# A change to a kernel

A Trainium2 kernel in raw Bass. Each change is traced through the code before it is run; then its result is given, and at the end why.

## The inputs

From the reference program:

~~~python
D_MODEL = 1024
BATCH = 1
SEQ = 256
DEPTH = 2
DEC_BATCH = 8
DEC_SEQ = 8
PAST_LEN = 256
PAGE_SIZE = 128
N_EVEN = (DEPTH + 1) // 2
N_ODD = DEPTH // 2
MOBA_HEADS = 8
MOBA_HEAD_DIM = 64
MOBA_BLOCK = 256
MOBA_TOPK = 3
QUERY_BLOCK = 128
ROPE_THETA = 10000.0
HG_HEADS = 4
HG_DK = 128
HG_DV = 128
HG_CHUNK = 64
LRU_WIDTH = D_MODEL
LRU_HEADS = 4
LRU_BLOCK = LRU_WIDTH // LRU_HEADS
CONV_WIDTH = 4
LRU_C = 8.0
N_GROUPS = 4
EXPERTS_PER_GROUP = 4
N_EXPERTS = N_GROUPS * EXPERTS_PER_GROUP
EXPERT_TOPK = 2
EXPERT_FF = D_MODEL // 2
NORM_EPS = 1e-6
MOBA_WIDTH = MOBA_HEADS * MOBA_HEAD_DIM
HG_KEY_WIDTH = HG_HEADS * HG_DK
HG_VAL_WIDTH = HG_HEADS * HG_DV
EVEN_SPLITS = (MOBA_WIDTH, 2 * MOBA_WIDTH, 3 * MOBA_WIDTH,
               3 * MOBA_WIDTH + HG_KEY_WIDTH,
               3 * MOBA_WIDTH + 2 * HG_KEY_WIDTH,
               3 * MOBA_WIDTH + 2 * HG_KEY_WIDTH + HG_VAL_WIDTH)
EVEN_IN_WIDTH = 3 * MOBA_WIDTH + 2 * HG_KEY_WIDTH + 2 * HG_VAL_WIDTH
~~~

The reference program's inputs, by name, type and shape:

~~~text
x_prompt: float32 [1, 256, 1024]
x_sample: float32 [8, 8, 1024]
c_prompt: float32 [1, 1024]
c_sample: float32 [8, 1024]
cache_k: float32 [1, 20, 128, 8, 64]
cache_v: float32 [1, 20, 128, 8, 64]
state_hgrn: float32 [1, 8, 4, 128, 128]
state_conv: float32 [1, 8, 3, 1024]
state_lru: float32 [1, 8, 1024]
page_table: int32 [8, 2]
ada_w: float32 [2, 1024, 6144]
ada_b: float32 [2, 6144]
norm_mix: float32 [2, 1024]
norm_ffn: float32 [2, 1024]
norm_final: float32 [1024]
w_in_even: float32 [1, 1024, 3584]
w_out_even: float32 [1, 1024, 1024]
hg_lower_bounds: float32 [2, 512]
hg_norm_w: float32 [1, 128]
w_in_odd: float32 [1, 1024, 2048]
conv_w: float32 [1, 4, 1024]
conv_b: float32 [1, 1024]
lru_wa: float32 [1, 4, 256, 256]
lru_ba: float32 [1, 1024]
lru_wx: float32 [1, 4, 256, 256]
lru_bx: float32 [1, 1024]
lru_lambda: float32 [1, 1024]
w_out_odd: float32 [1, 1024, 1024]
router_group_w: float32 [2, 1024, 4]
router_group_b: float32 [2, 4]
router_expert_w: float32 [2, 1024, 16]
router_expert_b: float32 [2, 16]
moe_w1: float32 [2, 16, 1024, 512]
moe_w3: float32 [2, 16, 1024, 512]
moe_w2: float32 [2, 16, 512, 1024]
~~~

## The kernel

This version passes the check below. Parts that the changes do not touch are left out, as marked.

~~~python
import itertools
from contextlib import ExitStack
import numpy as np
import concourse.bass as bass
from concourse import mybir
P = 128
D = 1024
DT = D // P
NP_TOK, NS_SEQ, S_LEN = 256, 8, 8
NS_TOK = NS_SEQ * S_LEN
T = NP_TOK + NS_TOK
NSEQ = 1 + NS_SEQ
TT = 3
TROWS = (128, 128, 64)
HEADS, DH = 8, 64
# ... lines 16 to 26 left out
CONV = 4
# ... lines 28 to 36 left out
PIECE = 4096
RING = 4
# ... lines 39 to 45 left out
AT_EVEN_OUT = AT_BESIDE + BESIDE
N_F, N_Q, N_I, N_G, N_QKV, N_TURN, N_MAIN = 0, 4, 8, 11, 15, 24, 30
KEYS = (2, 0, 1)
ADA_STEPS = (2, 2, 2, 2, 2, 2, 2, 2, 2, 1, 1, 0, 0)
ADA_ROW = {2: 1, 4: 2, 6: 3, 8: 4, 10: 5}
ADA_EV = {2: 1, 4: 2, 6: 3, 8: 4}
# ... lines 52 to 59 stand in the diff
C_NMIX = C_ADAB + 96
C_NFFN = C_NMIX + 16
C_NFIN = C_NFFN + 16
C_LB = C_NFIN + 8
C_HGW = C_LB + 8
C_CONVW = C_HGW + 1
C_CONVB = C_CONVW + 32
C_BA = C_CONVB + 8
C_BX = C_BA + 8
C_LAM = C_BX + 8
N_COLS = C_LAM + 8
# ... lines 71 to 89 left out
        self.eng, self.sem, self.n, self.it, self.per = eng, sem, 0, None, 0
# ... lines 91 to 99 left out
def build(nc, I, O):
    ctx = ExitStack()
    with ctx:
        sems = {}
        def sem(name):
            if name not in sems:
                sems[name] = ctx.enter_context(nc.semaphore(name))
            return sems[name]
        def sb(name, *shape, dt=F32):
            return ctx.enter_context(nc.sbuf_tensor(name, list(shape), dt))
        ring = [sb(f"ring{s}", P, PIECE) for s in range(RING)]
        wada = [r[:, :].rearrange("p (k c n) -> p k c n", k=2, c=4) for r in ring]
        w8 = [r[:, :].rearrange("p (k n) -> p k n", k=8) for r in ring]
        wab = [r[:, :].rearrange("p (e k n) -> p e k n", e=2, k=4) for r in ring]
        wab2 = [r[:, :].rearrange("p (e f n) -> p e f n", e=2, f=2) for r in ring]
        hT = sb("hT", P, DT, T)
        uT = sb("uT", P, DT, T)
        tmp = sb("tmp", P, DT, T)
        const = sb("const", P, N_CONST)
        cols = sb("cols", P, N_COLS)
        ones = sb("ones", P, P)
        cT = sb("cT", P, DT, CW)
        mods = sb("mods", P, 2, 48, NSEQ)
        gain = sb("gain", P, 4, DT, NSEQ)
        stat = sb("stat", P, 64)
        rstd = sb("rstd", P, T)
        rw = sb("rw", P, 2, DT, 20)
        rb = sb("rb", 1, 2, 20)
# ... lines 128 to 134 stand in the diff
        sadd = sb("sadd", P, 2, NS_TOK)
        def carve(at, *shape):
            n = int(np.prod(shape))
            assert at + n <= SCR, (at, n)
            v = scr[:, at:at + n]
            if len(shape) == 1:
                return v
            names = "abcd"[:len(shape)]
            return v.rearrange(f"p ({' '.join(names)}) -> p {' '.join(names)}",
                               **{c: s for c, s in zip(names, shape)})
# ... lines 145 to 155 left out
        S_END = carve(0, NSEQ, HG, P)
        ktok = tmp[:, :, :].rearrange("p m t -> p (m t)")[:, 0:1536].rearrange("p (t n) -> p t n", t=TT)
        S_MID = tmp[:, :, :].rearrange("p m t -> p (m t)")[:, 1536:2048].rearrange("p (h n) -> p h n", h=HG)
# ... lines 159 to 170 left out
        mixT = tmp
        mrows = [x.rearrange("p m t -> p (m t)")[:, 0:512] for x in (uT[:, 0:2, :], uT[:, 2:4, :])]
# ... lines 173 to 175 left out
        gT = carve(0, DT, T)
        recP = carve(2560, DT, NP_TOK + 3)
        recS = carve(4632, DT, NS_SEQ, S_LEN + 3)
        hist = carve(21120, DT, NS_SEQ, 3)
        xc = carve(5336, DT, T)
        rT = carve(7896, DT, T)
        iT = carve(10456, DT, T)
# ... lines 183 to 189 stand in the diff
        lg = carve(0, TT, 20)
        rt = carve(64, TT, 96)
        comb = carve(352, TT, NE + 4)
        slot = carve(412, TT, NE + 4)
        sel = carve(472, TT, NE)
# ... lines 195 to 220 left out
        def _(sp):
            def load(n, src, dst=None):
                s, r = n % RING, n // RING
                if r >= 1:
                    sp.wait_ge(sem(f"piece_used{s}"), r)
                sp.dma_start(ring[s][:, :] if dst is None else dst[s], src).then_inc(sem(f"piece_in{s}"), 16)
            halves = [r[:, :].rearrange("p (e n) -> p e n", e=2) for r in ring]
            def experts(l):
                at = AT_MOE[l]
                for p in range(NPAIR):
                    for i in range(6):
                        load(at + 6 * p + i, I["ew"][l, 2 * p:2 * p + 2, i, :, :].rearrange("e p n -> p e n"), halves)
                sp.wait_ge(sem("over_ready"), l + 1)
                most = sp.value_load(most_i[0:1, l:l + 1], min_val=0, max_val=NE - 1)
                for i in range(3):
                    load(at + 6 * NPAIR + i, I["ew"][l, bass.ds(most, 1), 2 * i:2 * i + 2, :, :]
                         .rearrange("o h p n -> p (o h) n"), halves)
# ... lines 238 to 240 left out
            for n in range(AT_ODD, AT_MOE[1]):
# ... lines 242 to 244 left out
        def _(pool):
# ... lines 246 to 248 left out
            pool.dma_start(S_END[:, 1:NSEQ, :, :], I["s0"]).then_inc(sem("s0_in"), 16)
# ... lines 250 to 254 left out
            for b in range(NS_SEQ):
                if b >= 4:
                    pool.wait_ge(sem("spv_used"), b - 3)
                for g in range(PAST_PAGES):
                    pg = pool.value_load(pages[0:1, 2 * b + g:2 * b + g + 1], min_val=0, max_val=N_PHYS - 1)
                    for i, src in enumerate((I["kT"], I["v"])):
                        pool.dma_start(KV[b % 4][:, i, g, :], src[bass.ds(pg, 1), :, :].rearrange("o p n -> p (o n)"))\
                            .then_inc(sem(f"past_in{b % 4}"), 16)
                if b == 3:
                    for n, (name, src) in enumerate((("k", ktk), ("v", vtok))):
                        pool.wait_ge(sem("main_ev"), N_QKV + 6 + 3 * n - N_Q)
                        pool.dma_start(O[name][0:256, :].rearrange("(t p) n -> p t n", p=P), src[:, 0:2, :])\
                            .then_inc(sem("kv_stored"), 16)
                        pool.dma_start(O[name][256:T, :], src[0:64, 2, :]).then_inc(sem("kv_stored"), 16)
            pool.wait_ge(sem("kv_stored"), 64)
# ... lines 270 to 276 stand in the diff
            pool.wait_ge(sem("ends_stored"), 32)
        @block.scalar
        def _(e):
            for name, dst in (("cT", cT[:, :, :]), ("xT", hT[:, :, :]), ("const", const[:, :]), ("cols", cols[:, :]),
                              ("rw", rw[:, :, :, :]), ("rb", rb[:, :, :])):
                e.dma_start(dst, I[name]).then_inc(sem("router_in" if name in ("rw", "rb") else f"{name}_in"), 16)
            def norm(n):
# ... lines 284 to 294 left out
                e.activation(rms if n else rms0, ps[7][:, 0:T], ACT.Sqrt, bias=const[:, K_EPS:K_EPS + 1], scale=1.0 / D)\
                    .then_inc(sem("rms_ready"), 1)
            def shift_prompt():
                e.wait_ge(sem("gain_ready"), 1)
                e.wait_ge(sem("h_scaled"), 1)
                for m in range(1, DT, 2):
                    e.activation(uT[:, m, 0:NP_TOK], tmp[:, m, 0:NP_TOK], ACT.Identity, scale=gain[:, 0, m, 0:1],
                                 bias=shift(0)[:, m, 0:1]).then_inc(sem("u_odd"), 1)
            def router(l):
                for n, (dst, src) in enumerate(((rt[:, :, 4:8], rt[:, :, 0:4]), (rt[:, :, 41:42], rt[:, :, 40:41]))):
                    e.wait_ge(sem("rexp_in"), 2 * l + n + 1)
                    e.activation(dst, src, ACT.Exp).then_inc(sem("rexp_out"), 1)
            def dense(l):
                def pair(p, it=None):
                    base = 8 * p if it is None else it * 16 + 8 * p
                    for k in range(8):
# ... lines 311 to 313 left out
                        e.activation(sig[:, k % 2, :], ps[k % 2][:, 0:T], ACT.Sigmoid).then_inc(sem(f"sg_ready{l}"), 1)
# ... lines 315 to 319 left out
            def routed(l):
# ... lines 321 to 327 left out
                for q in range(JOBS):
                    e.wait_ge(sem(f"h1_ps{l}"), q + 1)
                    if q < NPAIR:
                        e.activation(sg[:, :], ps[2][:, :], ACT.Sigmoid).then_inc(sem(f"sg_ready{l}"), 1)
                        gathered(q + 1)
                    else:
                        e.copy(sg[SLOTS:PAIR, :], ps[2][SLOTS:PAIR, :])
                        e.activation(sg[0:SLOTS, :], ps[2][0:SLOTS, :], ACT.Sigmoid).then_inc(sem(f"sg_ready{l}"), 1)
# ... lines 336 to 338 left out
            def experts(l):
                for n in range(6):
# ... lines 341 to 344 left out
                    e.activation(utok[0:TROWS[t], t, d0:d0 + 512], ps[n % 4][0:TROWS[t], :], ACT.Copy,
                                 scale=rcol[0:TROWS[t], t:t + 1]).then_inc(sem("utok_ev"), 1)
                router(l)
                e.wait_ge(sem("over_ready"), l + 1)
                over = e.value_load(over_i[0:1, 0:1], min_val=0, max_val=T)
                with e.If(over > 0):
# ... lines 351 to 356 stand in the diff
                    e.wait_ge(sem("ada_turned"), g)
                e.copy(mrows[min(g, 1)], ps[6][:, :]).then_inc(sem("ada_row"), 1)
            norm(0)
# ... lines 360 to 365 stand in the diff
                e.activation(f[:, h, :], ps[(N_F + h) % 3][:, 0:T], ACT.Sigmoid).then_inc(sem("f_ev"), 1)
            for n0, dst in ((N_Q, q), (N_G, g)):
                for h in range(HG):
                    e.wait_ge(sem("main_ps"), n0 + h + 1)
                    e.activation(dst[:, h, :], ps[(n0 + h) % 3][:, 0:T], ACT.Sigmoid).then_inc(sem("gate_ready"), 1)
# ... lines 371 to 375 left out
            for h in range(HG):
                e.wait_ge(sem("osum_ps"), h + 1)
                e.activation(sqo[:, h, :], ps[4 + h][:, 0:T], ACT.Sqrt, bias=const[:, K_EPS:K_EPS + 1], scale=1.0 / P)\
                    .then_inc(sem("orms_ready"), 1)
            for h in range(HEADS):
# ... lines 381 to 383 left out
                for i, (lo, hi) in enumerate(((0, 128), (128, 384))):
                    e.activation(sc[:, h % 2, lo:hi], sc[:, h % 2, lo:hi], ACT.Exp, bias=sm[:, h % 2, i:i + 1],
                                 accum_out=sm[:, h % 2, 4 + i:5 + i]).then_inc(sem("pexp_ready"), 1)
            for s in range(4):
                if HEADS + s in ADA_ROW:
                    ada_row(ADA_ROW[HEADS + s])
                e.wait_ge(sem("smax_ready"), s + 1)
                e.activation(sc[:, s % 2, 0:320], sc[:, s % 2, 0:320], ACT.Exp, bias=sm[:, s % 2, 0:1],
                             accum_out=sm[:, s % 2, 4:5]).then_inc(sem("sexp_ready"), 1)
# ... lines 393 to 413 stand in the diff
            for c in range(4):
                e.wait_ge(sem("y_ready"), c + 1)
                e.dma_start(O["yT"][:, 2 * c:2 * c + 2, :], uT[:, 2 * c:2 * c + 2, :]).then_inc(sem("y_stored"), 16)
            e.wait_ge(sem("y_stored"), 64)
        @block.tensor
        def _(pe):
            mm = pe.matmul
            def piece(n, rounds=None):
                v = 16 * (n // RING + 1)
                pe.wait_ge(sem(f"piece_in{n % RING}"), v if rounds is None else rounds * 16 + v)
            gone = []
            def used(n):
                gone.append(n % RING)
# ... lines 427 to 431 left out
            def group(out, pairs, first=True, final=True, u_of=None):
                for i, (a, b) in enumerate(pairs):
                    if u_of is not None:
                        u_chunk(u_of, i)
                    last = mm(out, a, b, start=(first and i == 0), stop=(final and i == len(pairs) - 1))
                    if gone and i < len(pairs) - 1:
                        last.then_inc(sem(f"piece_used{gone.pop(0)}"), 1)
                return last
# ... lines 440 to 449 left out
            def project(at, src, name, n0=0, u_of=None):
                piece(at)
                for m in range(4):
                    n = n0 + m
                    if n >= 4:
                        pe.wait_ge(sem(f"{name}_ev"), n - 3)
                    last = group(ps[n % 4][:, 0:T],
                                 [(w8[at % RING][:, k, P * m:P * m + P], src[:, k, :]) for k in range(DT)],
                                 u_of=u_of if n == 0 else None)
                    last.then_inc(sem(f"{name}_ps"), 1)
                used(at)
# ... lines 461 to 466 left out
            def of_features(at, n, m):
# ... lines 468 to 709 left out
            def project_out(at, src, name):
                for i in range(2):
                    project(at + i, src, name, 4 * i)
# ... lines 713 to 728 left out
            def dense(l):
                def pair(p, it=None):
                    at = AT_MOE[l] + 6 * p
# ... lines 732 to 800 left out
            def routed(l):
                at = AT_MOE[l]
# ... lines 803 to 923 left out
            def experts(l):
                slots(l)
                pe.wait_ge(sem("over_ready"), l + 1)
                over = pe.value_load(over_i[0:1, 0:1], min_val=0, max_val=T)
                before = list(gone)
                with pe.If(over > 0):
                    dense(l)
                after = list(gone)
                gone[:] = before
                with pe.Else():
                    routed(l)
                assert gone == after
            norm(1)
# ... lines 937 to 956 stand in the diff
            norm(4)
            assert not gone
        @block.vector
        def _(v):
            step = Chain(v, sem("v_step"))
            tt, ts, stt, cp = v.tensor_tensor, v.tensor_scalar, v.scalar_tensor_tensor, v.tensor_copy
            MUL, ADD, SUB, MAX, MIN, EQ, GE = ALU.mult, ALU.add, ALU.subtract, ALU.max, ALU.min, ALU.is_equal, ALU.is_ge
            def over(ap, n, axis=2):
                s = list(ap.shape)
                return ap.unsqueeze(axis).broadcast_to(s[:axis] + [n] + s[axis:])
            def bt(x):
                return x.rearrange("p (b t) -> p b t", t=S_LEN)
            def bt3(x):
                return x.rearrange("p m (b t) -> p m b t", t=S_LEN)
            def norm(n):
                v.wait_ge(sem("rms_ready"), n + 1)
                if n in (0, 4):
                    v.reciprocal(rstd[:, :], rms if n else rms0).then_inc(sem("rstd_ready"), 1)
                    v.wait_ge(sem("rstd_ready"), n + 1)
                if n == 0:
                    tt(tmp[:, :, :], hT[:, :, :], over(rstd[:, :], DT, 1), MUL).then_inc(sem("h_scaled"), 1)
                    v.wait_ge(sem("h_scaled"), 1)
                elif n == 4:
                    for c in range(4):
                        x = uT[:, 2 * c:2 * c + 2, :]
                        tt(x, x, over(rstd[:, :], 2, 1), MUL).then_inc(sem("y_ready"), 1)
                else:
                    step(tt(bt3(tmp[:, :, NP_TOK:T]), over(shift(n)[:, :, 1:NSEQ], S_LEN, 3),
                            over(bt(rms[:, NP_TOK:T]), DT, 1), MUL))
                    tt(uT[:, :, NP_TOK:T], uT[:, :, NP_TOK:T], tmp[:, :, NP_TOK:T], ADD)
                    for m in range(DT):
                        stt(uT[:, m, 0:NP_TOK], rms[:, 0:NP_TOK], shift(n)[:, m, 0:1], uT[:, m, 0:NP_TOK], MUL, ADD)\
                            .then_inc(sem("u_ready"), 1)
                    v.reciprocal(rstd[:, :], rms).then_inc(sem("rstd_ready"), 1)
                    v.wait_ge(sem("rstd_ready"), n + 1)
            def shift_first():
                us, ts_ = bt3(uT[:, :, NP_TOK:T]), bt3(tmp[:, :, NP_TOK:T])
                step(tt(us, ts_, over(gain[:, 0, :, 1:NSEQ], S_LEN, 3), MUL))
                tt(us, us, over(shift(0)[:, :, 1:NSEQ], S_LEN, 3), ADD)
                for m in range(0, DT, 2):
                    ts(uT[:, m, 0:NP_TOK], tmp[:, m, 0:NP_TOK], gain[:, 0, m, 0:1], shift(0)[:, m, 0:1], MUL, ADD)\
                        .then_inc(sem("u_ready"), 1)
            def gained(n, m):
                v.wait_ge(sem("h_ready"), DT * (n - 1) + m + 1)
                if n == 4:
                    ts(uT[:, m, :], hT[:, m, :], cols[:, C_NFIN + m:C_NFIN + m + 1], None, MUL)
                else:
                    ts(uT[:, m, 0:NP_TOK], hT[:, m, 0:NP_TOK], gain[:, n, m, 0:1], None, MUL)
            def gained_sample(n):
                tt(bt3(uT[:, :, NP_TOK:T]), bt3(hT[:, :, NP_TOK:T]), over(gain[:, n, :, 1:NSEQ], S_LEN, 3), MUL)
            def residual(n, name):
                for m in range(DT):
                    v.wait_ge(sem(f"{name}_ps"), m + 1)
                    src = ps[m % 4]
# ... lines 1011 to 1014 left out
                    tt(hT[:, m, NP_TOK:T], hT[:, m, NP_TOK:T], sadd[:, m % 2, :], ADD).then_inc(sem("h_ready"), 1)
# ... lines 1016 to 1023 left out
            def router(l):
# ... lines 1025 to 1032 left out
                cp(rcol[0:64, 2:3], ps[5][0:64, 66:67]).then_inc(sem("rcol_ready"), 1)
# ... lines 1034 to 1062 left out
            def slots(l):
# ... lines 1064 to 1082 left out
                ts(over_i[0:1, 0:1], fits[0:1, 3:4], fits[0:1, 4:5], 0.0, MAX, MAX).then_inc(sem("over_ready"), 1)
# ... lines 1084 to 1089 left out
            def routed(l):
# ... lines 1091 to 1107 left out
                def back_in(q):
                    v.wait_ge(sem(f"back_ps{l}"), q + 1)
                    cp(back, ps[4][:, 0:T]).then_inc(sem(f"back_ev{l}"), 1)
                def add_out(q):
                    for d in range(DT):
                        v.wait_ge(sem(f"out_ps{l}"), DT * q + d + 1)
                        src = ps[(7, 0, 1)[d % 3]][:, 0:T]
# ... lines 1115 to 1119 left out
                for q in range(JOBS):
# ... lines 1121 to 1137 left out
                    if q < NPAIR:
                        cp(actT, aT_in).then_inc(sem(f"actT_ev{l}"), 1)
# ... lines 1140 to 1145 left out
                    cp(ye[:, 0, :], ps[5][:, :]).then_inc(sem(f"ye_evv{l}"), 1)
# ... lines 1147 to 1149 left out
            def experts(l):
# ... lines 1151 to 1158 left out
                step(tt(bt3(yacc[:, :, NP_TOK:T]), bt3(yacc[:, :, NP_TOK:T]), over(gate(n)[:, :, 1:NSEQ], S_LEN, 3), MUL))
                step(tt(hT[:, :, NP_TOK:T], hT[:, :, NP_TOK:T], yacc[:, :, NP_TOK:T], ADD))
                for m in range(DT):
                    stt(hT[:, m, 0:NP_TOK], yacc[:, m, 0:NP_TOK], gate(n)[:, m, 0:1], hT[:, m, 0:NP_TOK], MUL, ADD)\
# ... lines 1163 to 1166 left out
            def dense(l):
                v.wait_ge(sem("utok_ps"), 6 * l + 6)
                tt(uT[:, :, :], uT[:, :, :], over(rstd[:, :], DT, 1), MUL)
                v.memset(yacc, 0.0).then_inc(sem(f"zeroed{l}"), 1)
                v.wait_ge(sem(f"zeroed{l}"), 1)
                def pair(p, it=None):
                    def k(x, per):
                        return x if it is None else it * (2 * per) + x
                    for x in range(2):
# ... lines 1176 to 1178 left out
                        for t, rows in enumerate(TROWS):
                            c = comb[0:rows, t, g:g + 1] if it is None else comb[0:rows, t, bass.ds(it * 4 + g, 1)]
                            last = ts(cdiag[0:rows, x, t, :], ident[0:rows, :], c, None, MUL)
                        last.then_inc(sem(f"spread_ready{l}"), 1)
                    for x in range(2):
                        v.wait_ge(sem(f"back_ps{l}"), k(2 * p + x + 1, 2))
                        cp(cb[:, x, :], ps[7][:, 0:T]).then_inc(sem(f"back_ev{l}"), 1)
# ... lines 1186 to 1201 left out
                    v.wait_ge(sem(f"out_ev{l}"), k(DT * (p + 1), DT))
                for p in range(2):
                    pair(p)
                with v.Fori(1, NPAIR // 2) as it:
                    for p in range(2):
# ... lines 1207 to 1213 stand in the diff
                b = cols[:, C_ADAB + 16 * g:C_ADAB + 16 * g + 16].rearrange("p (c m) -> p c m", c=4)
                tt(flat_mods[:, 16 * g:16 * g + 16, :].rearrange("p (c m) b -> p c m b", c=4),
                   ps[7][:, :].rearrange("p (m c b) -> p c m b", m=4, c=4)[:, :, :, 0:NSEQ],
                   over(b, NSEQ, 3), ADD).then_inc(sem("ada_ev"), 1)
            def gains(l, w):
                c = (C_NMIX, C_NFFN)[w] + 8 * l
                v.wait_ge(sem("ada_ev"), 3 * l + 1 + 2 * w)
                stt(gain[:, 2 * l + w, :, :], mods[:, l, 24 * w + 8:24 * w + 16, :], 1.0,
                    over(cols[:, c:c + 8], NSEQ), ADD, MUL).then_inc(sem("gain_ready"), 1)
# ... lines 1223 to 1230 left out
            step(ts(stat[:, 28:32], stat[:, 8:12], -1.0, 1.0, MUL, ADD))
            for h in range(HG):
                v.wait_ge(sem("f_ev"), h + 1)
                last = ts(f[:, h, :], f[:, h, :], stat[:, 28 + h:29 + h], stat[:, 8 + h:9 + h], MUL, ADD)
            step(last)
            ts(W[0], f, -1.0, 1.0, MUL, ADD).then_inc(sem("w_ready"), 1)
            step(ts(W[1], f, -1.0, 1.0, MUL, ADD))
# ... lines 1238 to 1245 left out
            step(cp(c8(pre)[:, :, 0:1], c8(f)[:, :, 0:1]))
            for i in range(1, CH):
                step(tt(c8(pre)[:, :, i:i + 1], c8(pre)[:, :, i - 1:i], c8(f)[:, :, i:i + 1], MUL))
            def paired(i):
                x = tot[i] if i else tot[0][:, :, 0:NP_TOK // CH]
                return x.rearrange("p h (b e) -> p h b e", e=2)
            step(cp(tot[0].rearrange("p h (c o) -> p (h c) o", o=1), c8(pre)[:, :, CH - 1:CH]))
            for i in range(LEVELS):
                step(tt(tot[i + 1], paired(i)[:, :, :, 0], paired(i)[:, :, :, 1], MUL))
            def gated(n, dst, w=None):
                h = n % 4 if n < N_I else n - N_G
                v.wait_ge(sem("gate_ready"), h + 1 if n < N_I else HG + h + 1)
                src = ps[n % 3][:, 0:T]
                if w is None:
                    tt(dst[:, h, :], dst[:, h, :], src, MUL).then_inc(sem("main_ev"), 1)
                else:
                    stt(dst[:, h, :], dst[:, h, :], w, src, MUL, MUL).then_inc(sem("main_ev"), 1)
            def straight(n, dst, t):
                rows = TROWS[t]
                v.wait_ge(sem("main_ps"), n + 1)
                cp(dst[0:rows, t, :], ps[n % 3][0:rows, :]).then_inc(sem("main_ev"), 1)
            def rotary(n, dst, t):
# ... lines 1268 to 1275 left out
                tt(b[:, :, 0:32], x[:, :, 32:64], over(sin[:, 0:32], HEADS, 1), MUL)
                step(tt(b[:, :, 32:64], x[:, :, 0:32], over(sin[:, 32:64], HEADS, 1), MUL))
                tt(dst[0:rows, t, :], rt1[0:rows, :], rt2[0:rows, :], ADD).then_inc(sem("main_ev"), 1)
                v.wait_ge(sem("main_ev"), n + 1 - N_Q)
            def masked():
                for t, rows in enumerate(TROWS):
# ... lines 1282 to 1284 left out
                    tt(AT[0:rows, t, :, 0:rows].rearrange("p h (c r) -> p h c r", r=CH), x, over(m, HG, 1), MUL)                        .then_inc(sem("at_ev"), 1)
            def level(i):
                v.wait_ge(sem("level_ps"), i + 1)
                m = const[:, K_ML + 64 * i:K_ML + 64 * i + 64]
                for t in range(2):
                    last = tt(AL[:, i, t, :, :], ps[7][:, 256 * t:256 * t + 256].rearrange("p (h n) -> p h n", h=HG),
                              over(m, HG, 1), MUL)
                last.then_inc(sem("level_ev"), 1)
                n = CH << i
                left = W[1][:, :, 0:NP_TOK].rearrange("p h (b e n) -> p h b e n", e=2, n=n)[:, :, :, 0, :]
                right = pre[:, :, 0:NP_TOK].rearrange("p h (b e n) -> p h b e n", e=2, n=n)[:, :, :, 1, :]
                tt(left, left, over(paired(i)[:, :, :, 1], n, 3), MUL)
                tt(right, right, over(paired(i)[:, :, :, 0], n, 3), MUL).then_inc(sem("level_ready"), 1)
                v.wait_ge(sem("level_ready"), i + 1)
            def turned_keys(n):
                t, rows = KEYS[n], TROWS[KEYS[n]]
                v.wait_ge(sem("keys_ps"), n + 1)
                cp(ktok[0:rows, t, :], ps[(3, 7, 3)[n]][0:rows, :]).then_inc(sem("keys_ev"), 1)
            def states():
                v.wait_ge(sem("upd_ps"), 1)
                cp(S_MID, ps[7][:, :].rearrange("p (h n) -> p h n", h=HG)).then_inc(sem("upd_ev"), 1)
                v.wait_ge(sem("upd_ev"), 1)
                v.wait_ge(sem("upd_ps"), 2)
                for h in range(HG):
                    last = stt(S_END[:, 0, h, :], S_MID[:, h, :], tot[LEVELS][:, h, 1:2], ps[3][:, P * h:P * h + P], MUL, ADD)
# ... lines 1310 to 1315 left out
            def expand(h):
                if h >= 2:
                    v.wait_ge(sem("supd_ps"), 2 * h - 2)
                tt(vx[h % 2][0:NS_TOK, :, :], over(vt[0:NS_TOK, 2, P * h:P * h + P], NS_SEQ, 1),
                   over(const[0:NS_TOK, K_SQ:K_SQ + NS_SEQ], P, 2), MUL).then_inc(sem("vx_ready"), 1)
            def decay(h):
                S = S_END[:, 1:NSEQ, h, :]
                last = tt(S, S, over(tot[0][:, h, 32:40], P, 2), MUL)
                return last
            def sample_states(h):
                for i in range(2):
                    n = 2 * h + i
                    v.wait_ge(sem("supd_ps"), n + 1)
# ... lines 1329 to 1334 stand in the diff
            tt(pre, pre, q, MUL).then_inc(sem("qpre_ready"), 1)
            for t in range(TT):
                straight(N_I + t, vt, t)
                weigh(2 + t)
            for h in range(HG):
                gated(N_G + h, g, cols[:, C_HGW:C_HGW + 1])
# ... lines 1341 to 1343 left out
            for i in range(9):
                n, dst, t = N_QKV + i, (qtok, ktk, vtok)[i // 3], i % 3
                if i < 6:
                    rotary(n, dst, t)
                else:
                    straight(n, dst, t)
# ... lines 1350 to 1373 left out
            for n in range(N_TURN, N_MAIN):
# ... lines 1375 to 1377 left out
                cp(qkT[:, w, :, P * t:P * t + rows], ps[n % 3][:, :].rearrange("p (a n) -> p a n", a=4)[:, :, 0:rows])\
                    .then_inc(sem("main_ev"), 1)
            for h in range(HG):
                v.wait_ge(sem("orms_ready"), h + 1)
                v.reciprocal(sqo[:, h, :], sqo[:, h, :]).then_inc(sem("orstd_ready"), 1)
# ... lines 1383 to 1391 left out
            def prompt_front(h):
# ... lines 1393 to 1395 left out
                stt(x, ps[h % 2][:, 0:384], SCALE, const[:, K_MP:K_MP + 384], MUL, ADD).then_inc(sem("pmask_done"), 1)
# ... lines 1397 to 1399 left out
                ts(s[:, 0:2], s[:, 2:4], -1.0, None, MUL).then_inc(sem("pmax_ready"), 1)
            def prompt_back(h):
                s, x = sm[:, h % 2, :], sc[:, h % 2, :]
                v.wait_ge(sem("pexp_ready"), 2 * h + 2)
                step(v.reciprocal(s[:, 6:8], s[:, 4:6]))
                ts(x[:, 0:128], x[:, 0:128], s[:, 6:7], None, MUL)
                ts(x[:, 128:384], x[:, 128:384], s[:, 7:8], None, MUL).then_inc(sem("p_ready"), 1)
# ... lines 1407 to 1409 left out
                cp(pT[:, h % 2, :], ps[2 + h % 2][:, 0:384]).then_inc(sem("pT_ready"), 1)
                if h % 2:
                    v.wait_ge(sem("ppv_ps"), h + 1)
                    cp(mixT[:, h // 2, 0:NP_TOK], ps[4 + h // 2 % 2][:, 0:NP_TOK]).then_inc(sem("ppv_ev"), 1)
# ... lines 1414 to 1420 left out
            for s in range(4):
# ... lines 1422 to 1425 left out
                ts(x[:, 0:256], ps[s % 2][:, 0:256], SCALE, None, MUL)
                stt(x[:, 256:320], ps[s % 2][:, 256:320], SCALE, const[:, K_MS + 64 * s:K_MS + 64 * s + 64], MUL, ADD)\
                    .then_inc(sem("smask_done"), 1)
                v.wait_ge(sem("smask_done"), s + 1)
                step(v.tensor_reduce(m[:, 2:3], x, AX, MAX))
                ts(m[:, 0:1], m[:, 2:3], -1.0, None, MUL).then_inc(sem("smax_ready"), 1)
                v.wait_ge(sem("sexp_ready"), s + 1)
                step(v.reciprocal(m[:, 6:7], m[:, 4:5]))
                ts(x, x, m[:, 6:7], None, MUL).then_inc(sem("s_ready"), 1)
                v.wait_ge(sem("sT_ps"), s + 1)
                cp(pT[:, s % 2, 0:256], ps[2 + s % 2][:, 0:256])
                cp(pT[0:64, s % 2, 256:384], ps[2 + s % 2][0:64, 256:384]).then_inc(sem("sT_ready"), 1)
                v.wait_ge(sem("spv_used"), 2 * s + 2)
                for e in range(2):
                    o = mixT[64 * e:64 * e + 64, 0:4, NP_TOK + 16 * s:NP_TOK + 16 * s + 16]\
                        .rearrange("p m (b t) -> p b m t", t=S_LEN)
                    i = ps[4 + s % 2][64 * e:64 * e + 64, 0:128].rearrange("p (b m n) -> p b m n", b=2, m=4)
                    last = cp(o, i[:, :, :, 8 * e:8 * e + 8])
# ... lines 1444 to 1449 left out
            residual(0, "res0")
            norm(1)
            router(0)
            experts(0)
            norm(2)
# ... lines 1455 to 1467 stand in the diff
                        ts(xp, rp, w, b, MUL, ADD)
                        last = ts(xs, rs, w, b, MUL, ADD)
# ... lines 1470 to 1529 stand in the diff
            experts(1)
            norm(4)
_OUTS = {"yT": (P, DT, T), "k": (T, 512), "v": (T, 512), "hgrn": (P, NSEQ, HG, P),
         "convT": (P, DT, NSEQ, 3), "lruT": (P, DT, NSEQ)}
def shape_constants():
    f = np.float32
    K = np.zeros((P, N_CONST), f)
    K[:, K_ID:K_ID + P] = np.eye(P, dtype=f)
    half = DH // 2
    inv = np.power(f(10000.0), -np.arange(half, dtype=f) / f(half)).astype(f)
    pos = np.concatenate([np.arange(NP_TOK), np.tile(PAST_PAGES * PAGE + np.arange(S_LEN), NS_SEQ)]).astype(f)
    ang = np.zeros((TT * P, half), f)
    ang[:T] = pos[:, None] * inv[None, :]
    cos, sin = np.cos(ang).astype(f), np.sin(ang).astype(f)
    for t in range(TT):
        r = slice(P * t, P * t + P)
        K[:, K_COS + DH * t:K_COS + DH * t + DH] = np.concatenate([cos[r], cos[r]], 1)
        K[:, K_SIN + DH * t:K_SIN + DH * t + DH] = np.concatenate([-sin[r], sin[r]], 1)
    row, col = np.arange(P)[:, None], np.arange(2 * P)[None, :]
    K[:, K_MP:K_MP + 128] = np.where(col[:, :P] <= row, 0, FAR)
    K[:, K_MP + 128:K_MP + 384] = np.where(col <= row + P, 0, FAR)
    e, q = np.arange(P) // 64, np.arange(P) % 8
    for s in range(4):
        key = np.arange(64)[None, :]
        ok = (key // 8 == (2 * s + e)[:, None]) & (key % 8 <= q[:, None])
        K[:, K_MS + 64 * s:K_MS + 64 * s + 64] = np.where(ok, 0, FAR)
    tok = np.arange(P)
# ... lines 1557 to 1561 left out
    K[:, K_SQ:K_SQ + NS_SEQ] = tok[:, None] // S_LEN == np.arange(NS_SEQ)
    K[:, K_RANK:K_RANK + 4] = [4, 3, 2, 1]
    K[:, K_EPS] = EPS
    K[:, K_TRI:K_TRI + P] = row < np.arange(P)[None, :]
    K[:, K_IOTA:K_IOTA + P] = np.arange(P)
    return K
def kernel(**a):
    import concourse.bacc as bacc
    from concourse.bass_utils import run_bass_kernel_spmd
    a = {k: np.asarray(x) for k, x in a.items()}
    def feat(x):
        return np.ascontiguousarray(x.reshape(x.shape[0], -1, P).transpose(2, 1, 0))
    def columns(x):
        return x.reshape(-1, P).T
    def pieces(w, n):
        k = w.shape[0] // P
        return w.reshape(k, P, -1, n).transpose(2, 1, 0, 3).reshape(-1, P, k * n)
    even = pieces(a["w_in_even"][0], 512)
    def thirds(l):
        up = [a[n][l].reshape(NE, 2, 4, P, FF).transpose(0, 1, 3, 2, 4).reshape(NE, 2, P, PIECE // 2)
              for n in ("moe_w1", "moe_w3")]
        down = a["moe_w2"][l].reshape(NE, 2, 2, P, D).transpose(0, 1, 3, 2, 4).reshape(NE, 2, P, PIECE // 2)
        return np.concatenate([*up, down], 1)
    lru = np.stack([a["lru_wa"][0], a["lru_wx"][0]]).reshape(2, 4, 2, P, 256).transpose(3, 0, 1, 2, 4).reshape(1, P, PIECE)
    odd = pieces(a["w_in_odd"][0], 512)
    def quarters(w):
# ... lines 1588 to 1594 stand in the diff
                                                   "hg_norm_w", "conv_w", "conv_b", "lru_ba", "lru_bx", "lru_lambda")], 1)
    rw = np.concatenate([a["router_group_w"], a["router_expert_w"]], 2).reshape(2, DT, P, 20).transpose(2, 0, 1, 3)
    rb = np.concatenate([a["router_group_b"], a["router_expert_b"]], 1)[None]
    n_phys = a["cache_k"].shape[1]
    kT = a["cache_k"][0].reshape(n_phys, PAGE, PAIRS, P).transpose(0, 3, 2, 1).reshape(n_phys, P, 512)
    arrays = {
        "w": w, "ew": np.stack([thirds(0), thirds(1)]), "xT": feat(x), "cT": np.concatenate([feat(c), np.zeros((P, DT, CW - NSEQ), np.float32)], 2), "cols": cols, "const": shape_constants(), "rw": rw, "rb": rb,
# ... lines 1602 to 1608 left out
    arrays = {f"in_{k}": np.ascontiguousarray(x) for k, x in arrays.items()}
    I = {k[3:]: nc.dram_tensor(k, x.shape, mybir.dt.from_np(x.dtype), kind="ExternalInput").ap() for k, x in arrays.items()}
# ... lines 1611 to 1616 left out
    conv = r["out_convT"].transpose(2, 3, 1, 0).reshape(1, NSEQ, 3, D)
    lru = r["out_lruT"].transpose(2, 1, 0).reshape(1, NSEQ, D)
    C = np.ascontiguousarray
    return (C(y[:NP_TOK].reshape(1, NP_TOK, D)), C(y[NP_TOK:].reshape(NS_SEQ, S_LEN, D)),
            *(C(x[:NP_TOK].reshape(1, 1, NP_TOK, HEADS, DH)) for x in kv),
            *(C(x[NP_TOK:].reshape(1, NS_SEQ, S_LEN, HEADS, DH)) for x in kv),
            C(hg[:, :1]), C(hg[:, 1:]), C(conv[:, :1]), C(conv[:, 1:]), C(lru[:, :1]), C(lru[:, 1:]))
~~~

## The check

Each version is built for the chip and then run in the instruction-level simulator with its race detector on. The run must end, and the outputs must be finite and agree with the reference within bounds. A version can fail by a data race, a semaphore race, a deadlock, NaN or inf, wrong values, a read of memory that it has not written, or a refusal by the build. The simulator fills memory that was never written with NaN and refuses most reads of bytes that still belong to an earlier tile. The race detector takes semaphore waits and drains, with what follows from them, as order. Queue order serves between TensorE's matmuls and transposes, except in the row-tile case below; on another engine it does not order a compute instruction's write after an earlier compute instruction's read, whatever the distance. It also counts as data races, when nothing orders them, two engines on one PSUM bank and 32-partition quadrant, reads included; two matmuls from different row tiles of one tiling mode into one bank and quadrant; and two Pool instructions in which different Q7 cores both read or both write the same 16 partitions, the cores being counted from each operand's start partition. A wait on an engine's compute instruction covers its earlier compute instructions. Most reads of SBUF or PSUM bytes last written under another tensor's name are refused, padding included.

## Change 1, to the kernel above

~~~diff
--- before.py
+++ after.py
@@ -52,8 +52,8 @@
 MOE_PIECES = 6 * NPAIR + 3
 AT_MOE = (AT_EVEN_OUT + 2, AT_EVEN_OUT + 2 + MOE_PIECES + 7)
 AT_ODD = AT_MOE[0] + MOE_PIECES
-AT_LRU = AT_ODD + 4
-AT_ODD_OUT = AT_LRU + 1
+AT_LRU = AT_ODD + 3
+AT_ODD_OUT = AT_ODD + 5
 N_PIECES = AT_MOE[1] + MOE_PIECES
 assert AT_ODD_OUT + 2 == AT_MOE[1] and 12 % RING == 0
 C_ADAB = 0
@@ -128,7 +128,7 @@
         over_i = sb("over_i", 1, 1, dt=mybir.dt.int32)
         most_i = sb("most_i", 1, 2, dt=mybir.dt.int32)
         pages = sb("pages", 1, 2 * NS_SEQ, dt=mybir.dt.int32)
-        SCR = 23672
+        SCR = 23616
         scr = sb("scr", P, SCR)
         banks = ctx.enter_context(nc.psum_tensor("banks", [P, 8, 512], F32))
         ps = [banks[:, b, :] for b in range(8)]
@@ -183,7 +183,8 @@
         aT = carve(13016, DT, T)
         t1 = carve(15576, DT, T)
         hs = carve(18136, DT, T)
-        lsp = carve(20696, 6, DT)
+        lsp = sb("lsp", P, 7, DT)
+        gt = tmp
         lru0 = carve(20760, DT, NS_SEQ)
         ends = carve(20824, DT, NSEQ)
         cst = carve(20900, DT, NSEQ, 3)
@@ -270,7 +271,7 @@
             pool.wait_ge(sem("h_ready"), 2 * DT)
             pool.dma_start(hist, I["convT"]).then_inc(sem("hist_in"), 16)
             pool.dma_start(lru0, I["lruT"]).then_inc(sem("hist_in"), 16)
-            pool.wait_ge(sem("ends_ready"), 1)
+            pool.wait_ge(sem("ends_ready"), 2)
             pool.dma_start(O["lruT"], ends).then_inc(sem("ends_stored"), 16)
             pool.dma_start(O["convT"], cst).then_inc(sem("ends_stored"), 16)
             pool.wait_ge(sem("hgrn_stored"), 16)
@@ -351,6 +352,12 @@
                     dense(l)
                 with e.Else():
                     routed(l)
+            def gelu(i):
+                e.wait_ge(sem("gelu_in"), i + 1)
+                e.activation(gt[:, 4 * i:4 * i + 4, :], gt[:, 4 * i:4 * i + 4, :], ACT.Tanh).then_inc(sem("gelu_out"), 1)
+            def root(i):
+                e.wait_ge(sem("om_ready"), i + 1)
+                e.activation(t1[:, 4 * i:4 * i + 4, :], t1[:, 4 * i:4 * i + 4, :], ACT.Sqrt).then_inc(sem("root_ready"), 1)
             def ada_row(g):
                 e.wait_ge(sem("ada_ps"), g + 1)
                 if g >= 2:
@@ -360,6 +367,7 @@
             ada_row(0)
             shift_prompt()
             e.wait_ge(sem("lb_in"), 1)
+            e.activation(lsp[:, 1, :], lsp[:, 0, :], ACT.Exp, scale=-1.0).then_inc(sem("lam_out"), 1)
             e.activation(stat[:, 8:12], stat[:, 12:16], ACT.Sigmoid).then_inc(sem("lb_ready"), 1)
             for h in range(HG):
                 e.wait_ge(sem("main_ps"), N_F + h + 1)
@@ -393,21 +401,25 @@
             norm(1)
             experts(0)
             norm(2)
-            e.wait_ge(sem("lam_in"), 1)
-            e.activation(lsp[:, 1, :], lsp[:, 0, :], ACT.Exp, scale=-1.0).then_inc(sem("lam_out"), 1)
-            for m in range(16):
-                e.wait_ge(sem("lru_ready"), m + 1)
-                dst, b = ((rT, C_BA), (iT, C_BX))[m // 8]
-                e.activation(dst[:, m % 8, :], ps[4 + m % 4][:, 0:T], ACT.Sigmoid,
-                             bias=cols[:, b + m % 8:b + m % 8 + 1]).then_inc(sem("lru_ev"), 1)
-                if m == 7:
-                    e.wait_ge(sem("gelu_in"), 1)
-                    e.activation(t1, t1, ACT.Tanh).then_inc(sem("gelu_out"), 1)
-            e.wait_ge(sem("loga_ready"), 1)
-            e.activation(aT, rT, ACT.Exp).then_inc(sem("a_ready"), 1)
-            e.activation(t1, rT, ACT.Tanh, scale=-1.0).then_inc(sem("a_ready"), 1)
-            e.wait_ge(sem("om_ready"), 1)
-            e.activation(t1, t1, ACT.Sqrt).then_inc(sem("root_ready"), 1)
+            for h in range(4):
+                for i in range(4):
+                    dst, b, m = (rT, iT)[i // 2], (C_BA, C_BX)[i // 2], 2 * h + i % 2
+                    e.wait_ge(sem("lru_ready"), 4 * h + i + 1)
+                    e.activation(dst[:, m, :], ps[4 + i][:, 0:T], ACT.Sigmoid,
+                                 bias=cols[:, b + m:b + m + 1]).then_inc(sem("lru_ev"), 1)
+                if h % 2:
+                    half = slice(2 * h - 2, 2 * h + 2)
+                    if h == 3:
+                        gelu(0)
+                        root(0)
+                    e.wait_ge(sem("lru_ev"), 4 * h + 4)
+                    for m in range(half.start, half.stop):
+                        e.activation(aT[:, m, :], rT[:, m, :], ACT.Exp, scale=lsp[:, 5, m:m + 1])
+                    for m in range(half.start, half.stop):
+                        e.activation(t1[:, m, :], rT[:, m, :], ACT.Tanh, scale=lsp[:, 6, m:m + 1])\
+                            .then_inc(sem("a_ready"), 1)
+            root(1)
+            gelu(1)
             norm(3)
             experts(1)
             norm(4)
@@ -937,20 +949,46 @@
             router(0)
             experts(0)
             norm(2)
-            for i in range(4):
+            for i in range(2):
                 project(AT_ODD + i, uT, "odd", 4 * i, u_of=2)
-            pe.wait_ge(sem("conv_ready"), CONV)
-            piece(AT_LRU)
+            def branch(m):
+                at = AT_ODD + 2 if m < 4 else AT_ODD + 4
+                if m % 4 == 0:
+                    piece(at)
+                pe.wait_ge(sem("odd_ev"), m + 5)
+                group(ps[m % 4][:, 0:T], [(w8[at % RING][:, k, P * (m % 4):P * (m % 4) + P], uT[:, k, :]) for k in range(DT)])\
+                    .then_inc(sem("odd_ps"), 1)
+                if m % 4 == 3:
+                    used(at)
             wl = ring[AT_LRU % RING][:, :].rearrange("p (g h k n) -> p g h k n", g=2, h=4, k=2)
-            for m in range(16):
-                g, h, j = m // 8, m % 8 // 2, m % 2
-                if m >= 4:
-                    pe.wait_ge(sem("lru_ev"), m - 3)
-                last = group(ps[4 + m % 4][:, 0:T], [(wl[:, g, h, k, P * j:P * j + P], xc[:, 2 * h + k, :]) for k in range(2)])
-                last.then_inc(sem("lru_ready"), 1)
-            used(AT_LRU)
+            def gates(h):
+                if h == 0:
+                    piece(AT_LRU)
+                pe.wait_ge(sem("conv_ready"), 2 * h + 2)
+                for i in range(4):
+                    if h >= 1:
+                        pe.wait_ge(sem("lru_ev"), 4 * h + i - 3)
+                    group(ps[4 + i][:, 0:T], [(wl[:, i // 2, h, k, P * (i % 2):P * (i % 2) + P], xc[:, 2 * h + k, :])
+                                              for k in range(2)]).then_inc(sem("lru_ready"), 1)
+                if h == 3:
+                    used(AT_LRU)
+            for h in range(4):
+                branch(h)
+                gates(h)
+            for m in range(4, DT):
+                branch(m)
             pe.wait_ge(sem("odd_mix_ready"), 1)
-            project_out(AT_ODD_OUT, xc, "res1")
+            piece(AT_ODD_OUT)
+            w = w8[AT_ODD_OUT % RING]
+            for m in range(4):
+                pe.wait_ge(sem("odd_ev"), 13 + m)
+                group(ps[m][:, 0:T], [(w[:, k, P * m:P * m + P], xc[:, k, :]) for k in range(4)], final=False)
+            pe.wait_ge(sem("odd_mix_ready"), 2)
+            for m in range(4):
+                group(ps[m][:, 0:T], [(w[:, k, P * m:P * m + P], xc[:, k, :]) for k in range(4, DT)], first=False)\
+                    .then_inc(sem("res1_ps"), 1)
+            used(AT_ODD_OUT)
+            project(AT_ODD_OUT + 1, xc, "res1", 4)
             norm(3)
             router(1)
             experts(1)
@@ -1207,7 +1245,25 @@
                         pair(p, it)
             v.wait_ge(sem("cols_in"), 16)
             v.wait_ge(sem("const_in"), 16)
+            L = [lsp[:, i, :] for i in range(7)]
+            step(ts(L[2], cols[:, C_LAM:C_LAM + DT], -1.0, None, MUL))
+            tt(L[0], L[2], cols[:, C_LAM:C_LAM + DT], MAX)
             tt(stat[:, 12:16], cols[:, C_LB:C_LB + 4], cols[:, C_LB + 4:C_LB + 8], SUB).then_inc(sem("lb_in"), 1)
+            def decay_rates():
+                v.wait_ge(sem("lam_out"), 1)
+                step(ts(L[3], L[1], 2.0, None, ADD))
+                step(v.reciprocal(L[3], L[3]))
+                step(tt(L[3], L[3], L[1], MUL))
+                step(tt(L[4], L[3], L[3], MUL))
+                step(ts(L[5], L[4], 1.0 / 17, 1.0 / 15, MUL, ADD))
+                for k in range(13, 0, -2):
+                    step(tt(L[5], L[5], L[4], MUL))
+                    step(ts(L[5], L[5], 1.0 / k, None, ADD))
+                step(tt(L[5], L[5], L[3], MUL))
+                step(ts(L[2], L[2], 0.0, None, MAX))
+                step(stt(L[5], L[5], 2.0, L[2], MUL, ADD))
+                ts(L[6], L[5], 8.0, None, MUL)
+                step(ts(L[5], L[5], -8.0, None, MUL))
             flat_mods = mods[:, :, :, :].rearrange("p l m b -> p (l m) b")
             def ada(g):
                 v.wait_ge(sem("ada_turned"), g + 1)
@@ -1329,6 +1385,7 @@
                     S = S_END[:, 1 + 4 * i:5 + 4 * i, h, :]
                     ins = tt(S, S, ps[(7, 3)[i]][:, :].rearrange("p (b n) -> p b n", b=4), ADD)
                     ins.then_inc(sem("supd_ev"), 1)
+            decay_rates()
             for h in range(HG):
                 gated(N_Q + h, q)
             v.wait_ge(sem("main_ev"), HG)
@@ -1455,13 +1512,10 @@
             v.wait_ge(sem("hist_in"), 32)
             v.memset(recP[:, :, 0:3], 0.0)
             cp(recS[:, :, :, 0:3], hist)
-            L = [lsp[:, i, :] for i in range(6)]
-            step(ts(L[2], cols[:, C_LAM:C_LAM + DT], -1.0, None, MUL))
-            tt(L[0], L[2], cols[:, C_LAM:C_LAM + DT], MAX).then_inc(sem("lam_in"), 1)
-            def conv(j):
-                for m in range(DT):
+            def conv(m):
+                xp, xs = xc[:, m, 0:NP_TOK], bt(xc[:, m, NP_TOK:T])
+                for j in range(CONV):
                     w = cols[:, C_CONVW + 8 * j + m:C_CONVW + 8 * j + m + 1]
-                    xp, xs = xc[:, m, 0:NP_TOK], bt(xc[:, m, NP_TOK:T])
                     rp, rs = recP[:, m, j:j + NP_TOK], recS[:, m, :, j:j + S_LEN]
                     if j == 0:
                         b = cols[:, C_CONVB + m:C_CONVB + m + 1]
@@ -1470,60 +1524,77 @@
                     else:
                         stt(xp, rp, w, xp, MUL, ADD)
                         last = stt(xs, rs, w, xs, MUL, ADD)
+                    if j < CONV - 1:
+                        step(last)
                 last.then_inc(sem("conv_ready"), 1)
-                v.wait_ge(sem("conv_ready"), j + 1)
-            for n in range(16):
+            for n in range(8):
                 v.wait_ge(sem("odd_ps"), n + 1)
-                src, m = ps[n % 4], n % 8
-                if n < 8:
-                    tt(recP[:, m, 3:3 + NP_TOK], src[:, 0:NP_TOK], rstd[:, 0:NP_TOK], MUL)
-                    tt(recS[:, m, :, 3:3 + S_LEN], bt(src[:, NP_TOK:T]), bt(rstd[:, NP_TOK:T]), MUL).then_inc(sem("odd_ev"), 1)
-                else:
-                    tt(gT[:, m, :], src[:, 0:T], rstd[:, :], MUL).then_inc(sem("odd_ev"), 1)
-                    if n < 8 + CONV:
-                        v.wait_ge(sem("odd_ev"), 8)
-                        conv(n - 8)
-            v.wait_ge(sem("odd_ev"), 16)
-            c = float(np.sqrt(2.0 / np.pi))
-            step(tt(t1, gT, gT, MUL))
-            step(ts(t1, t1, 0.044715 * c, c, MUL, ADD))
-            tt(t1, t1, gT, MUL).then_inc(sem("gelu_in"), 1)
+                src = ps[n % 4]
+                tt(recP[:, n, 3:3 + NP_TOK], src[:, 0:NP_TOK], rstd[:, 0:NP_TOK], MUL)
+                tt(recS[:, n, :, 3:3 + S_LEN], bt(src[:, NP_TOK:T]), bt(rstd[:, NP_TOK:T]), MUL).then_inc(sem("odd_ev"), 1)
+                v.wait_ge(sem("odd_ev"), n + 1)
+                conv(n)
             cp(cst[:, :, 0, :], recP[:, :, NP_TOK:NP_TOK + 3])
             cp(cst[:, :, 1:NSEQ, :], recS[:, :, :, S_LEN:S_LEN + 3])
-            v.wait_ge(sem("lam_out"), 1)
-            step(ts(L[3], L[1], 2.0, None, ADD))
-            step(v.reciprocal(L[3], L[3]))
-            step(tt(L[3], L[3], L[1], MUL))
-            step(tt(L[4], L[3], L[3], MUL))
-            step(ts(L[5], L[4], 1.0 / 17, 1.0 / 15, MUL, ADD))
-            for k in range(13, 0, -2):
-                step(tt(L[5], L[5], L[4], MUL))
-                step(ts(L[5], L[5], 1.0 / k, None, ADD))
-            step(tt(L[5], L[5], L[3], MUL))
-            step(ts(L[2], L[2], 0.0, None, MAX))
-            step(stt(L[5], L[5], 2.0, L[2], MUL, ADD))
-            step(ts(L[5], L[5], -8.0, None, MUL))
-            v.wait_ge(sem("gelu_out"), 1)
-            stt(gT, t1, 1.0, gT, ADD, MUL)
-            v.wait_ge(sem("lru_ev"), 16)
-            tt(rT, rT, over(L[5], T), MUL).then_inc(sem("loga_ready"), 1)
-            step(tt(iT, iT, xc, MUL))
-            v.wait_ge(sem("a_ready"), 2)
-            step(tt(hs, aT, aT, MUL))
-            stt(t1, hs, 1.0, t1, ADD, MUL).then_inc(sem("om_ready"), 1)
-            v.wait_ge(sem("root_ready"), 1)
-            step(tt(t1, t1, iT, MUL))
-            a0 = bt3(aT[:, :, NP_TOK:T])[:, :, :, 0]
-            x0 = bt3(t1[:, :, NP_TOK:T])[:, :, :, 0]
-            step(tt(lru0, lru0, a0, MUL))
-            tt(x0, x0, lru0, ADD)
-            v.memset(aT[:, :, 0:1], 0.0)
-            step(v.memset(bt3(aT[:, :, NP_TOK:T])[:, :, :, 0:1], 0.0))
-            step(v.tensor_tensor_scan(hs.rearrange("p m t -> p (m t)"), aT.rearrange("p m t -> p (m t)"),
-                                      t1.rearrange("p m t -> p (m t)"), 0.0, MUL, ADD))
-            cp(ends[:, :, 0:1], hs[:, :, NP_TOK - 1:NP_TOK])
-            cp(ends[:, :, 1:NSEQ], bt3(hs[:, :, NP_TOK:T])[:, :, :, S_LEN - 1]).then_inc(sem("ends_ready"), 1)
-            stt(xc, hs, 0.5, gT, MUL, MUL).then_inc(sem("odd_mix_ready"), 1)
+            v.wait_ge(sem("conv_ready"), DT)
+            def branch(m):
+                v.wait_ge(sem("odd_ps"), 9 + m)
+                tt(gT[:, m, :], ps[m % 4][:, 0:T], rstd[:, :], MUL).then_inc(sem("odd_ev"), 1)
+            c = float(np.sqrt(2.0 / np.pi))
+            def halves(i):
+                return [x[:, 4 * i:4 * i + 4, :] for x in (gT, gt, xc, iT, aT, t1, hs, lru0, ends)]
+            def cubic(i):
+                g_, u_ = halves(i)[0:2]
+                v.wait_ge(sem("odd_ev"), 12 + 4 * i)
+                step(tt(u_, g_, g_, MUL))
+                step(ts(u_, u_, 0.044715 * c, c, MUL, ADD))
+                tt(u_, u_, g_, MUL).then_inc(sem("gelu_in"), 1)
+            def input_gate(i):
+                x_, i_ = halves(i)[2:4]
+                v.wait_ge(sem("lru_ev"), 8 * i + 8)
+                step(tt(i_, i_, x_, MUL))
+            def one_minus(i):
+                a_, t_, h_ = halves(i)[4:7]
+                v.wait_ge(sem("a_ready"), 4 * i + 4)
+                step(tt(h_, a_, a_, MUL))
+                stt(t_, h_, 1.0, t_, ADD, MUL).then_inc(sem("om_ready"), 1)
+            def recur(i):
+                i_, a_, t_, h_, l_, e_ = halves(i)[3:9]
+                v.wait_ge(sem("root_ready"), i + 1)
+                step(tt(t_, t_, i_, MUL))
+                a0, x0 = bt3(a_[:, :, NP_TOK:T])[:, :, :, 0], bt3(t_[:, :, NP_TOK:T])[:, :, :, 0]
+                step(tt(l_, l_, a0, MUL))
+                tt(x0, x0, l_, ADD)
+                v.memset(a_[:, :, 0:1], 0.0)
+                step(v.memset(bt3(a_[:, :, NP_TOK:T])[:, :, :, 0:1], 0.0))
+                step(v.tensor_tensor_scan(h_.rearrange("p m t -> p (m t)"), a_.rearrange("p m t -> p (m t)"),
+                                          t_.rearrange("p m t -> p (m t)"), 0.0, MUL, ADD))
+                cp(e_[:, :, 0:1], h_[:, :, NP_TOK - 1:NP_TOK])
+                cp(e_[:, :, 1:NSEQ], bt3(h_[:, :, NP_TOK:T])[:, :, :, S_LEN - 1]).then_inc(sem("ends_ready"), 1)
+            def mixed(i):
+                g_, u_, x_ = halves(i)[0:3]
+                h_ = halves(i)[6]
+                v.wait_ge(sem("gelu_out"), i + 1)
+                step(stt(g_, u_, 1.0, g_, ADD, MUL))
+                stt(x_, h_, 0.5, g_, MUL, MUL).then_inc(sem("odd_mix_ready"), 1)
+            branch(0)
+            branch(1)
+            input_gate(0)
+            branch(2)
+            one_minus(0)
+            branch(3)
+            cubic(0)
+            recur(0)
+            input_gate(1)
+            mixed(0)
+            branch(4)
+            branch(5)
+            one_minus(1)
+            branch(6)
+            recur(1)
+            branch(7)
+            cubic(1)
+            mixed(1)
             residual(2, "res1")
             norm(3)
             router(1)
@@ -1588,7 +1659,7 @@
         return w.reshape(4, 2, P, 3, 4, 512).transpose(3, 0, 2, 1, 4, 5).reshape(-1, P, PIECE)
     ada = np.concatenate([quarters(a["ada_w"][0]), quarters(a["ada_w"][1])])
     w = np.concatenate([ada[0:4], even[4:5], even[3:4], even[5:7], even[0:3], ada[4:],
-                        pieces(a["w_out_even"][0], 512), odd[2:4], odd[0:2], lru, pieces(a["w_out_odd"][0], 512)])
+                        pieces(a["w_out_even"][0], 512), odd[2:4], odd[0:1], lru, odd[1:2], pieces(a["w_out_odd"][0], 512)])
     x = np.concatenate([a["x_prompt"].reshape(-1, D), a["x_sample"].reshape(-1, D)])
     c = np.concatenate([a["c_prompt"], a["c_sample"]])
     cols = np.concatenate([columns(a[n]) for n in ("ada_b", "norm_mix", "norm_ffn", "norm_final", "hg_lower_bounds",
~~~

### Trace

1. Hunks in order.
 - Piece indices: `AT_LRU = AT_ODD + 3`, `AT_ODD_OUT = AT_ODD + 5`.
 - `SCR` falls from 23672 to 23616 words. `lsp` becomes its own tensor `[P, 7, DT]`, and `gt = tmp`.
 - Pool waits for `ends_ready` 2.
 - Scalar: `gelu(i)` and `root(i)` work on halves. The `Exp` into `lsp[:, 1, :]` moves to the start. Gates are evacuated per head, and `Exp`/`Tanh` run per column with scales from `lsp` rows 5 and 6.
 - Tensor: `branch(m)` uses banks 0–3 and `gates(h)` banks 4–7. The output projection is split at `k = 4`.
 - Vector: `decay_rates()` comes early, `conv(m)` runs per column, and the tail becomes `branch`, `input_gate`, `one_minus`, `cubic`, `recur`, `mixed`.
 - Host: the `w` order is `odd[2:4], odd[0:1], lru, odd[1:2]`.

2. Pieces. Offsets 0 and 1 are `odd[2:4]`, 2 is `odd[0:1]`, 3 is `lru`, 4 is `odd[1:2]`, and 5 and 6 are the output. `branch` takes offset 2 for m < 4 and offset 4 otherwise. `AT_ODD_OUT + 2` is `AT_ODD + 7`, which equals `AT_MOE[1]`. `used(AT_ODD+2)` follows branch(3), and the first group of gates(3) releases it. `used(AT_LRU)` is released in branch(4), and offset 4 in the first output group. Each release follows the last reader in matmul order, so the ring stays consistent.

3. Space. `lsp` is 7*8 = 56 words per partition, and `SCR` shrinks by 56 words, so the printed growth is zero. The highest printed carve end is `hist`, 21120 + 192 = 21312. Some carves are in lines left out, so their bound cannot be summed here. In the odd layer gT ends at 2560, recP at 4632, recS at 5336, xc at 7896, rT at 10456, iT at 13016, aT at 15576, t1 at 18136 and hs at 20696. These are disjoint.

4. Does `gt` read or overwrite something of `tmp`? `cubic` writes each half before reading it, under the same tensor `tmp`. The last printed vector read of `tmp`, in norm(2), precedes `v.wait_ge(sem("rstd_ready"), n + 1)`, which covers it. The scalar part of `norm` is left out. Its use of `tmp`, if any, precedes `rms_ready` 3, which vector has awaited.

5. PSUM banks 0–3. Branch m is projection number 8+m in bank m%4, and the previous user is number m+4. `pe.wait_ge(sem("odd_ev"), m + 5)` is exactly its evacuation: m=0 waits 5, m=3 waits 8, m=7 waits 12. The output group m waits 13+m, the evacuation of branch 4+m. The accumulation pauses for `odd_mix_ready` 2 with four banks each holding one group, and nothing else touches those banks meanwhile. `first=False` resumes them correctly.

6. PSUM banks 4–7. gates(0) waits `conv_ready` 2, which vector raises after norm(2) has seen `rms_ready` 3, so scalar's read of bank 7 is finished. For h=1, i=0 the wait is `lru_ev` 1; for h=3, i=3 it is 12, the release of head 2's bank 7. Scalar reads `ps[4 + i]` at `lru_ready` 4h+i+1. The indices rT/iT and column 2h + i%2 match the weight view. No bank is shared by two engines without an order between them here.

7. Could the queues wait in a ring? Vector finishes eight convs before branch(0). PE's branch(0..3) need only `odd_ev` 5..8, all from the first loop. Gates h needs `conv_ready` 2h+2 and earlier `lru_ev`. Scalar after head 1 gives `a_ready` 4, and after head 3's sigmoids waits `gelu_in` 1, which needs branches 0–3 and `one_minus(0)` (`a_ready` 4). It then takes `om_ready` 1, already raised, and gives `root_ready` 1. Then scalar gives `a_ready` 8, vector's `one_minus(1)` answers, root(1) lets recur(1) go, branch(7) gives `odd_ev` 16, `cubic(1)` feeds gelu(1), and `mixed(1)` ends. No cycle appears.

8. conv(m). `v.wait_ge(sem("odd_ev"), n + 1)` covers the recurrent branch evacuation, the memset and the `hist` copy issued before. Each tap j<3 is stepped, and j=3 increments `conv_ready`. `input_gate(0)` reads xc after `v.wait_ge(sem("conv_ready"), DT)`. The removed per-tap `conv_ready` waits are replaced by the steps.

9. Halves on vector. `input_gate`, the squaring in `one_minus`, and the products in `recur` are stepped before their dependants. `a0` is read in `step(tt(l_, l_, a0, MUL))` before the memsets of `a_`. `mixed(0)` overwrites xc half 0 after `lru_ev` 8, when gates 0 and 1 have been read by PE, and after the stepped read in `input_gate(0)`. The matmuls of gates 2 and 3 use columns 4–7. No unordered pair is left there.

10. Early decay constants. `tt(L[0], L[2], ...)` is covered by the later `lb_in` increment, which scalar awaits before its `Exp` into row 1. `decay_rates` waits for `lam_out`, so row 1 is ordered. Scalar's reads of rows 5 and 6 come after `lru_ready`, which follows PE's wait on `conv_ready`, so vector's writes precede them.

11. End of `decay_rates`: `ts(L[6], L[5], 8.0, None, MUL)` and then `step(ts(L[5], L[5], -8.0, None, MUL))`. The first reads row 5 of `lsp`, all 8 words on 128 partitions. The second writes the same 8 words. Is there a wait between them? The first has neither `step` nor `then_inc`. The second is an argument of `step`, so it is already issued when `step` acts on it. Usage such as `step(last)` confirms that `step` takes an instruction already issued. The chain's wait can therefore only come after the write.

12. Could queue order close it? The check orders only by semaphore waits and drains outside TensorE; on VectorE queue order does not order a write after an earlier read, at any distance. The Trainium skill's VectorE page describes a DRAIN between ops but calls it a start-to-start gap and not a data-visibility fence, so it gives no completion order to rest on. The kernel treats such pairs the same way: `rotary` ends with `v.wait_ge(sem("main_ev"), n + 1 - N_Q)` after its read of `rt1`/`rt2`, before the next call rewrites them. The earlier step, `step(stt(L[5], ...))`, orders only what precedes the read of L[5]. Nothing lies between the read and the overwrite, so the pair is unordered on every schedule.

13. The old code had only the -8.0 update, directly after a step; the added L[6] line introduces the reader. Values would be right in order: L[5] = -8·softplus for exp and L[6] = +8·softplus for tanh, equal to tanh(-log a).

14. Weighing. The rest closes: banks by `odd_ev`/`lru_ev`, halves by steps, the ring by the index map. The one fault found is the write of L[5] after the unwaited read by the L[6] instruction. It occurs early, in the even layer's vector stream, and is certain. The forecast is that the race detector reports a data race in SBUF on `lsp`.

Verdict before the run: it fails with a data race (chance of passing: 6 in 100).

### Result

The version passed the check. It also gave the right result on a Trainium2 chip.

## Why change 1 passed

A near version failed with a data race:

~~~text
RaceCondition: Single-core race (core 0)
READ(scr) without proper synchronization with prior op WRITE(scr) which is Activation instruction #133, but this READ is only synchronized with Activation instructions through #132.
Prior Instruction I-1048 : ACT Activation wait:S[lru_ready]>=5 out=[dt.float32@scr_set+8536:[[23616, 128], [1, 320]]] in=[dt.float32@banks_set+2048:[[4096, 128], [1, 320]], dt.float32@cols_set+187:[[209, 128], [1, 1]], 1, 0] func=ActivationFunctionType.Sigmoid  update:S[lru_ev]++1
[cut]
~~~

From that version to this one:

~~~diff
--- before.py
+++ after.py
@@ -413,4 +413,5 @@
                         gelu(0)
                         root(0)
+                    e.wait_ge(sem("lru_ev"), 4 * h + 4)
                     for m in range(half.start, half.stop):
                         e.activation(aT[:, m, :], rT[:, m, :], ACT.Exp, scale=lsp[:, 5, m:m + 1])
~~~

The easiest place to break is scalar's own read-after-write on `rT`. Sigmoids fill `rT`, then `Exp` and `Tanh` on the same queue read four columns. `e.wait_ge(sem("lru_ev"), 4 * h + 4)` orders them: 8 at h=1 for columns 0 to 3, 16 at h=3 for columns 4 to 7. `a_ready` on the Tanhs also covers the earlier Exps.

The near version lacks only that wait. Its message shows the Sigmoid waiting `lru_ready` 5, at h=1, i=0. It writes from offset 8536 = 7896 + 2*320, which is `rT` column 2. The message does not print the unordered READ. In the printed code only the `Exp` and `Tanh` loops read `rT`, and that column's `Exp` comes first. Order through #132 fits PE's chain: `gates(1)` waits `lru_ev` up to 4 before its last `lru_ready`. #133 is the fifth.

The rule comes from the message, and the VectorE skill page agrees: it reports a stale ScalarE accumulator output read by the next op.

The `L[5]` pair has no printed semaphore edge, yet the checker accepted it; why is not shown. On the chip, VectorE is strict FIFO, and the overwrite reads each word it replaces over the same pattern, so a late first read is implausible. The chip result was right.

The trace in hindsight. Step 14 went wrong, and so did the comparison with `rotary` in step 12. Step 12 took `ts(L[6], L[5], 8.0, None, MUL)` followed by `step(ts(L[5], L[5], -8.0, None, MUL))` as unordered "on every schedule", and step 14 called the fault certain and forecast a data race on `lsp`, which was not reported. Step 11 read the missing edge correctly, and the stated check rule supports the suspicion. But certainty was assumed for an in-place update that itself reads the same eight words, and the comparison with `rotary` is not like for like: that wait guards scratch which the next call rewrites from other inputs. The accepted run brought no report on this pair, and the printed code does not say why.

No step visited scalar's reads of `rT`. Step 7 followed counts for deadlock and step 10 followed only rows of `lsp`. The printed loop shows the Sigmoid into `dst[:, m, :]`, the wait `4 * h + 4`, then `aT[:, m, :], rT[:, m, :]`. PE's `lru_ev` waits reach only 4 by the end of `gates(1)` and 12 by the end of `gates(3)`, so the explicit wait was needed.

To carry over. When whole-tensor activations are split into halves on the engine that also produces their input, check that a wait reaches the last producing instruction of each half. A missing edge before a same-engine in-place update is a reason for suspicion, but this run shows that it does not make a reported race certain; it does not show that such pairs are safe in general.
